# A change to a kernel

A Trainium2 kernel in raw Bass. Each change is traced through the code before it is run; then its result is given, and at the end why.

## The inputs

From the reference program:

~~~python
D_MODEL = 1024
BATCH = 1
SEQ = 2048
DEPTH = 1
N_MIXERS = 2
N_POOL_LAYERS = (DEPTH + N_MIXERS - 1) // N_MIXERS
N_LRU_LAYERS = DEPTH // N_MIXERS
N_META = 16
POOL_WINDOWS = (2, 4, 8, 16)
N_POOL_GROUPS = len(POOL_WINDOWS)
POOL_GROUP = D_MODEL // N_POOL_GROUPS
LRU_WIDTH = D_MODEL
LRU_HEADS = 4
LRU_HEAD_DIM = LRU_WIDTH // LRU_HEADS
LRU_C = 8.0
CONV_WIDTH = 4
CONV_LEFT = 1
N_DIRS = 2
N_EXPERTS = 16
CAPACITY_FACTOR = 2
D_EXPERT = 2048
RMS_EPS = 1e-6
kernel_name = "hybrid_pool_rglru_ec_moe_encoder"
_drawn_inputs = setup_inputs
def setup_inputs(seed: int = 0) -> dict:
    key = jax.random.key(seed)
    ks = jax.random.split(key, 20)
    f32 = jnp.float32
    nrm = lambda k, s: jax.random.normal(k, s, f32)
    R, H, hd = LRU_WIDTH, LRU_HEADS, LRU_HEAD_DIM
    a8 = jax.random.uniform(ks[12], (N_LRU_LAYERS, N_DIRS, R), f32, 0.9, 0.999)
    s = a8 ** (1.0 / LRU_C)
    lam = jnp.log(s) - jnp.log1p(-s)
    return {
        "x": nrm(ks[0], (BATCH, SEQ, D_MODEL)),
        "meta_tokens": nrm(ks[1], (N_META, D_MODEL)),
        "norm_mix": 1.0 + 0.02 * nrm(ks[2], (DEPTH, D_MODEL)),
        "norm_ffn": 1.0 + 0.02 * nrm(ks[3], (DEPTH, D_MODEL)),
        "norm_final": 1.0 + 0.02 * nrm(ks[4], (D_MODEL,)),
        "pool_w": nrm(ks[5], (N_POOL_LAYERS, N_POOL_GROUPS, POOL_GROUP, POOL_GROUP)) * POOL_GROUP ** -0.5,
        "pool_scale": 1.0 + 0.02 * nrm(ks[6], (N_POOL_LAYERS, D_MODEL)),
        "lru_w_in": nrm(ks[7], (N_LRU_LAYERS, D_MODEL, 2 * R)) * D_MODEL ** -0.5,
        "lru_conv_w": nrm(ks[8], (N_LRU_LAYERS, CONV_WIDTH, R)) * CONV_WIDTH ** -0.5,
        "lru_conv_b": 0.01 * nrm(ks[9], (N_LRU_LAYERS, R)),
        "lru_w_gates": nrm(ks[10], (N_LRU_LAYERS, N_DIRS, 2, H, hd, hd)) * hd ** -0.5,
        "lru_b_gates": 0.01 * nrm(ks[11], (N_LRU_LAYERS, N_DIRS, 2, H, hd)),
        "lru_lambda": lam,
        "lru_w_out": nrm(ks[13], (N_LRU_LAYERS, R, D_MODEL)) * R ** -0.5,
        "router_w": nrm(ks[14], (DEPTH, D_MODEL, N_EXPERTS)) * D_MODEL ** -0.5,
        "moe_w_gate": nrm(ks[15], (DEPTH, N_EXPERTS, D_MODEL, D_EXPERT)) * D_MODEL ** -0.5,
        "moe_w_up": nrm(ks[16], (DEPTH, N_EXPERTS, D_MODEL, D_EXPERT)) * D_MODEL ** -0.5,
        "moe_w_down": nrm(ks[17], (DEPTH, N_EXPERTS, D_EXPERT, D_MODEL)) * D_EXPERT ** -0.5,
    }
def setup_inputs(seed=0):
    import zlib
    import numpy as np
    out = dict(_drawn_inputs(seed))
    spreads = {}
    factors = {'meta_tokens': 6.924,
     'norm_mix': 3.501,
     'norm_ffn': 4.969,
     'norm_final': 2.862,
     'pool_scale': 3.45}
    for name, (base, spread) in spreads.items():
        noise = np.random.default_rng([zlib.crc32(name.encode()), seed]).standard_normal(out[name].shape)
        drawn = base * np.exp(spread * noise) if base else spread * noise
        out[name] = __import__('jax').numpy.asarray(drawn.astype(out[name].dtype))
    for name, factor in factors.items():
        out[name] = (out[name] * factor).astype(out[name].dtype)
    return out
~~~

## The kernel

This version passes the check below. Parts that the changes do not touch are left out, as marked.

~~~python
from contextlib import ExitStack
import numpy as np
import concourse.bass as bass
from concourse import mybir
D = 1024
SEQ = 2048
META = 16
T = SEQ + META
NE = 16
CAP = 2 * T // NE
F = 2048
WINDOWS = (2, 4, 8, 16)
# ... lines 13 to 15 left out
P = 128
KD = D // P
KF = F // P
HALO = 8
STEP = P - 2 * HALO
NT = -(-(T - 2 * HALO) // STEP)
LAST = T - P
NFIN = SEQ // P
NEG_SLOT = -1000.0
# ... lines 25 to 30 stand in the diff
UNITS = (float(1 << HALF_BITS), 1.0)
STEPS = tuple(tuple(unit * DIGIT ** (ROUNDS - 1 - j) for j in range(ROUNDS)) for unit in UNITS)
KEYS_V = 10
COUNT_V = 8 * 112
COUNT_A = T - COUNT_V
LEFT = CAP - 256
TOK_BLOCKS = ((0, 128), (128, 128), (256, LEFT))
SMALL_ROWS = KD * LEFT
ROW = 272
PICKED = 256 + SMALL_ROWS
# ... lines 41 to 46 left out
def constant_columns():
    cols = {}
    at = 0
    for name, n in (("pool", 3 * G * P), ("ident", P), ("tri", P), ("same_expert", P), ("first", NE),
                    ("slots", PICKED), ("reset", NE * NT), ("valid", NT), ("valid_m1", NT),
                    ("tok_hi", NT), ("tok_lo", NT), ("chunk", 1), ("fold", NE), ("far", 1), ("tok", NT), ("search", 2 * (ROUNDS + 1))):
        cols[name] = (at, at + n)
        at += n
    return cols, at
def constants():
# ... lines 57 to 61 left out
    for kind, start in enumerate((0, STEP, LAST)):
        for g, win in enumerate(WINDOWS):
# ... lines 64 to 74 left out
    put("first", k[:, None] == np.arange(NE)[None, :])
    slots = np.append(np.arange(256), 256 + np.arange(SMALL_ROWS) % LEFT)
    put("slots", np.broadcast_to(slots - SLOT0, (P, PICKED)))
    reset = np.ones((P, NE, NT))
    reset[:, :, 0] = 0
    put("reset", reset)
# ... lines 81 to 93 left out
    put("far", FAR + k)
    rank = k // NE
    search = np.zeros((P, 2, ROUNDS + 1))
    for half, steps in enumerate(STEPS):
        search[:, half, 0] = rank * steps[0] - UNITS[half] / 2
        for j, step in enumerate(steps):
            below = steps[j + 1] if j + 1 < ROUNDS else 0.0
            search[:, half, j + 1] = rank * (below - step) - step
    put("search", search)
    return a
def encoder_kernel(nc: bass.Bass, x, meta_tokens, norm_mix, norm_ffn, norm_final, pool_w, pool_scale,
# ... lines 105 to 117 left out
    list_rows = nc.dram_tensor("list_rows", [CAP, 2], i32, kind="Internal").ap()
# ... lines 119 to 123 left out
    with ctx:
        def sb(name, shape, dt, where=ctx):
            return where.enter_context(nc.sbuf_tensor(name, shape, dt))
        def sem(name):
            return ctx.enter_context(nc.semaphore(name))
# ... lines 129 to 134 left out
        slot = sb("slot", [P, 20], f32)
        vals = sb("vals", [P, 20, 5], bf16)
        slot_rows = sb("slot_rows", [P, NE, NT], i32)
# ... lines 138 to 141 left out
        far = sb("far", [P, 1], f32)
        listed = sb("listed", [P, 3, 5], f32)
        picked = sb("picked", [P, 2, NE, NT], bf16)
        tile_cum = sb("tile_cum", [P, 2, NE, NT], f32)
        need = sb("need", [P, NE], f32)
        rank = sb("rank", [P, 2, NE, NT], f32)
        chosen = sb("chosen", [P, NE, NT], f32)
        place = sb("place", [P, NE, NT], f32)
        reset = sb("reset", [P, NE * NT], f32)
        chunk = sb("chunk", [P, 1], f32)
        eps = sb("eps", [P, 1], f32)
        carrier = sb("carrier", [P, 2], f32)
        x_left = sb("x_left", [P, P], f32)
        phase12 = ExitStack()
        cst = sb("cst", [P, NCONST], f32, phase12)
        ones = sb("ones", [P, P], f32, phase12)
        ones_b = sb("ones_b", [P, P], bf16, phase12)
        tri_b = sb("tri_b", [P, P], bf16, phase12)
        phase1 = ExitStack()
        pw = sb("pw", [P, KD, GD], f32, phase1)
        pw_hi = sb("pw_hi", [P, KD, GD], f32r, phase1)
        pw_lo = sb("pw_lo", [P, KD, GD], f32r, phase1)
        nmix = sb("nmix", [P, KD], f32, phase1)
        pscale = sb("pscale", [P, D], f32, phase1)
        nffn = sb("nffn", [P, D], f32, phase1)
        rw = sb("rw", [P, KD, NE], f32, phase1)
        rw_wide = sb("rw_wide", [P, KD, QUAD], f32, phase1)
        partial = sb("partial", [P, 2, P], f32, phase1)
# ... lines 170 to 184 left out
        aff = sb("aff", [P, NT, NE], f32, phase2)
# ... lines 186 to 204 left out
        phase12.close()
        idx = sb("idx", [P, 3], i32)
        gates = sb("gates", [P, 3], f32)
        part = sb("part", [P, 3], f32)
# ... lines 209 to 213 left out
        picks = sb("picks", [P, 20, PICKED], bf16)
        x_hi = sb("x_hi", [P, KD, ROW], f32r)[:, :, 0:CAP]
        x_lo = sb("x_lo", [P, KD, ROW], f32r)[:, :, 0:CAP]
        hid_hi = sb("hid_hi", [P, KF, ROW], f32r)[:, :, 0:CAP]
        hid_lo = sb("hid_lo", [P, KF, ROW], f32r)[:, :, 0:CAP]
        silu = sb("silu", [P, 4, CAP], f32)
        hid = sb("hid", [P, 2, CAP], f32)
        x_rows = sb("x_rows", [P, 3, D], f32)
        y_t = sb("y_t", [P, KD, CAP], f32)
        y_rows = sb("y_rows", [P, 3, D], f32)
        y_left = sb("y_left", [P, KD, LEFT], f32)
        y_small = sb("y_small", [SMALL_ROWS, P], f32)
# ... lines 226 to 234 left out
        bank = ctx.enter_context(nc.psum_tensor("bank", [P, 8, 512], f32))
# ... lines 236 to 243 left out
        def key_columns(i, b):
            if b < 4:
                pieces = [(bank[:, b, :].rearrange("p (c t) -> p c t", c=4)[:, :, HALO:P - HALO],
                           key_t[:, i, 448 * b:448 * b + 448].rearrange("p (c t) -> p c t", c=4))]
            else:
                pieces = [(bank[:, 4, 0:2 * P].rearrange("p (c t) -> p c t", c=2)[:, :, HALO:P - HALO],
                           key_t[:, i, 1792:2016].rearrange("p (c t) -> p c t", c=2)),
                          (bank[:, 4, 3 * P - 40:3 * P], key_t[:, i, 2024:T])]
            if b == 0:
                pieces.append((bank[:, 0, 0:HALO], key_t[:, i, 2016:2024]))
            return pieces
        def two_banks(b):
            return bank[:, b:b + 2, :].rearrange("p a b -> p (a b)")
# ... lines 257 to 287 left out
        route_v = sem("route_v")
# ... lines 289 to 308 left out
        picked_done = sem("picked_done")
        vals_done = sem("vals_done")
        prefixed = sem("prefixed")
        split_hi = sem("split_hi")
        split_lo = sem("split_lo")
        picks_done = sem("picks_done")
        listed_ps = sem("listed_ps")
        list_v = sem("list_v")
        list_ready = sem("list_ready")
        list_kept = sem("list_kept")
        aff_saved = sem("aff_saved")
        slotted = sem("slotted")
        list_copied = sem("list_copied")
# ... lines 322 to 328 stand in the diff
        quarters = sem("quarters")
        silu_done = sem("silu_done")
        hid_done = sem("hid_done")
        hid_hi_done = sem("hid_hi_done")
        hid_lo_done = sem("hid_lo_done")
        y_t_done = sem("y_t_done")
# ... lines 335 to 345 left out
        last_setup = sem("last_setup")
        last_placed = sem("last_placed")
        last_added = sem("last_added")
        last_squared = sem("last_squared")
        last_inverted = sem("last_inverted")
        last_scaled = sem("last_scaled")
# ... lines 352 to 357 stand in the diff
        def turned_x(i):
            if i < KD // 2:
                return bank[:, 4 + i, :].rearrange("p (k t) -> p k t", k=2)
            return bank[:, 4, 0:SMALL_ROWS].rearrange("p (k t) -> p k t", k=KD)
        def x_part(x, i):
            return x[:, 2 * i:2 * i + 2, 0:256] if i < KD // 2 else x[:, :, 256:CAP]
# ... lines 364 to 370 left out
        def _(sp):
            def load_tile(t, s, rows=None):
                src = x2[ds(STEP * t - META, P), :] if rows is None else rows
                sp.dma_start(h_in[:, s, :], src).then_inc(loaded_h[s], 16)
# ... lines 375 to 389 left out
            with nc.allow_non_contiguous_dma(reason="a column"):
                sp.dma_start(far[:], consts[:, cols["far"][0]:cols["far"][1]]).then_inc(loaded_c, 16)
            sp.dma_start(reset[:], consts[:, cols["reset"][0]:cols["reset"][1]]).then_inc(loaded_c, 16)
            sp.dma_start(cst[:, POOL_COLS:], consts[:, POOL_COLS:]).then_inc(loaded_c, 16)
            sp.dma_start(nfin[:], norm_final.partition_broadcast(P)).then_inc(loaded_c, 16)
            def tile_out(i0, j, load=None):
                if isinstance(j, int):
# ... lines 397 to 415 left out
            def load_piece(view, e, c, s, down=False):
                src = view[e, :, :, c * 256:(c + 1) * 256] if not down else view
                sp.dma_start(raw[:, s, :].rearrange("p (k f) -> p k f", k=8), src).then_inc(loaded_w[s], 16)
# ... lines 419 to 423 left out
            def gate_up_pieces(e, col, at):
                for n, view in enumerate((gate_v, up_v, gate_v, up_v)):
                    sp.wait_ge(split_lo, at + 2 * n)
                    src = view[ds(e, 1), :, :, ds(col + 256 * (n // 2), 256)]
                    sp.dma_start(raw[:, n, :].rearrange("p (k f) -> p k f", k=8),
                                 src.rearrange("o p k f -> (o p) k f"))\
                      .then_inc(loaded_w[n], 16)
            def expert_pieces(n):
                with sp.Fori(1, 4) as b:
                    gate_up_pieces(n, 512 * b, QE * n + 8 * b - 6)
                for m in range(8):
                    sp.wait_ge(split_lo, QE * n + 32 + 2 * m - 6)
                    src = down_v[ds(n, 1), :, (m % 2) * 8:(m % 2) * 8 + 8, (m // 2) * 256:(m // 2) * 256 + 256]
                    sp.dma_start(raw[:, m % 4, :].rearrange("p (k f) -> p k f", k=8),
                                 src.rearrange("o p k f -> (o p) k f"))\
# ... lines 439 to 444 left out
        def _(pool):
# ... lines 446 to 448 left out
            nc.gpsimd.memset(ones_b[:], 1.0).then_inc(setup_p, 1)
            nc.gpsimd.memset(rw_wide[:], 0.0).then_inc(rw_widened, 1)
            nc.gpsimd.memset(slot[:], NEG_SLOT).then_inc(setup_p, 1)
            nc.gpsimd.memset(vals[:], 0.0).then_inc(setup_p, 1)
            nc.gpsimd.memset(listed[:], 0.0).then_inc(setup_p, 1)
# ... lines 454 to 458 left out
            nc.gpsimd.tensor_copy(tri_b[:], const("tri")).then_inc(setup_p, 1)
            nc.gpsimd.tensor_copy(iota[:], const("slots")).then_inc(setup_p, 1)
            pool.wait_ge(setup_p, 9)
            for k, name in enumerate(("tok_hi", "tok_lo")):
                nc.gpsimd.tensor_copy(vals[:, 0:NT, k], const(name)).then_inc(vals_done, 1)
            nc.gpsimd.tensor_copy(pair_now[:, :, 0], const("tok")).then_inc(list_copied, 1)
# ... lines 465 to 478 stand in the diff
                                        ALU.subtract).then_inc(split_lo, 1)
            pool.wait_ge(aff_turned, 1)
            src = aff[:, 0:NT, 0]
            pool.wait_ge(bits_split, 2)
            for c0 in range(0, NT, 4):
                c1 = min(c0 + 4, NT)
                nc.gpsimd.tensor_copy(key[:, 1, c0:c1], many_keys(1, c0, c1)).then_inc(keyed_p, 1)
            nc.gpsimd.tensor_copy(aff_kept[:].rearrange("p e c -> p c e"), aff[:, 0:NT, :]).then_inc(aff_saved, 1)
            for k in range(3):
                dst = vals[:, 0:NT, 2 + k]
                nc.gpsimd.tensor_copy(dst, src).then_inc(vals_done, 1)
                if k < 2:
                    pool.wait_ge(vals_done, 3 + 2 * k)
                    nc.gpsimd.tensor_tensor(rest[:], src, dst, ALU.subtract).then_inc(vals_done, 1)
                    pool.wait_ge(vals_done, 4 + 2 * k)
                    src = rest[:]
            def send_list(n):
                pool.wait_ge(list_copied, 2 * n + 1)
                nc.gpsimd.tensor_copy(slot_now[:], slot_rows[:, ds(n + 1, 1), :].rearrange("p a c -> p (a c)"))\
# ... lines 498 to 502 left out
                for c in range(NT):
# ... lines 504 to 506 left out
                    pool.indirect_dma_start(list_rows, bass.IndirectOffsetOnAxis(ap=slot_now[:, c:c + 1], axis=0),
                                            pair_now[:, c, :], None, bounds_check=CAP - 1, oob_is_err=False)\
# ... lines 509 to 512 left out
                with nc.allow_non_contiguous_dma(reason="a list of pairs"):
                    pool.dma_start(listed_rows[:, 0:2, :], list_rows[0:256, :].rearrange("(b p) v -> p b v", p=P))\
                        .then_inc(list_read, 16)
                    for t in range(LEFT):
                        pool.dma_start(listed_rows[t:SMALL_ROWS:LEFT, 2, :],
                                       list_rows[256 + t].partition_broadcast(KD)).then_inc(list_read, 16)
            for s in range(2):
# ... lines 520 to 527 stand in the diff
                send_list(n)
                pool.wait_ge(list_ready, 3 * n + 6)
                pool.wait_ge(carrier_set, CARRIES * n + 2 + NT)
                pool.wait_ge(x_turned, XT * n + XT)
                carry_wait()
                gather()
                pool.wait_ge(y_rows_done, 5 * n + 5)
# ... lines 535 to 538 left out
                for b in range(2):
                    pool.indirect_dma_start(h_acc, bass.IndirectOffsetOnAxis(ap=idx_now[:, b:b + 1], axis=0),
                                            y_rows[:, b, :], None, compute_op=ALU.add).then_inc(scattered, 16)
                pool.indirect_dma_start(h_chunks, bass.IndirectOffsetOnAxis(ap=idx_small[0:SMALL_ROWS, :], axis=0),
                                        y_small[:], None, compute_op=ALU.add).then_inc(scattered, 16)
            pool.wait_ge(scattered, 48 * (NE - 1))
            for b, (_, k) in enumerate(TOK_BLOCKS):
                pool.indirect_dma_start(h_rows[0:k, b, :], None, h_acc,
                                        bass.IndirectOffsetOnAxis(ap=idx[0:k, b:b + 1], axis=0))\
# ... lines 548 to 552 left out
            def invert_final(t, s, turns):
                pool.wait_ge(fin_squared, t + 1)
                nc.gpsimd.tensor_tensor(fin[:, s, 1:2], fin[:, s, 0:1], eps_sum[:, 0:1], ALU.add)\
# ... lines 556 to 566 left out
            nc.gpsimd.tensor_tensor(last_ms[:, 0], half_ss[:, 0], half_ss[:, 1], ALU.add).then_inc(last_setup, 1)
            pool.wait_ge(last_setup, 4)
            nc.gpsimd.tensor_tensor(last_ms[:, 1], last_ms[:, 0], eps_sum[:], ALU.add).then_inc(last_setup, 1)
# ... lines 570 to 574 left out
            for b, (_, k) in enumerate(TOK_BLOCKS):
# ... lines 576 to 581 left out
        def _(act):
            def root(dst, src, done):
                nc.scalar.activation(dst, src, ACT.Sqrt, bias=eps[:, 0:1], scale=1.0 / D).then_inc(done, 1)
# ... lines 585 to 595 left out
            def step(i0, j):
                def here(a):
                    return i0 + a in range(NT) or not isinstance(j, int)
# ... lines 599 to 641 left out
            def key_out(i, b):
                act.wait_ge(key_turned, 5 * i + b + 1)
                for src, dst in key_columns(i, b):
                    nc.scalar.activation(dst, src, ACT.Copy).then_inc(key_out_a, 1)
# ... lines 646 to 669 left out
            def load_final(t, s):
                nc.scalar.dma_start(x_rows[:, s, :], h_acc[ds(P * t + META, P), :]).then_inc(fin_loaded[s], 16)
# ... lines 672 to 676 left out
            def store_final(t, s):
                act.wait_ge(fin_scaled, t + 1)
                nc.scalar.dma_start(out[0, ds(P * t, P), :], x_rows[:, s, :]).then_inc(fin_stored[s], 16)
# ... lines 680 to 690 left out
            def round_x(i, done):
                act.wait_ge(x_turned, done)
# ... lines 693 to 717 left out
            def down(n, last=False):
                for q in range(16):
# ... lines 720 to 723 left out
                    if q % 4 >= 2:
# ... lines 725 to 727 left out
                        nc.scalar.activation(y_t[:, m], bank[:, m % 4, 0:CAP], ACT.Copy).then_inc(y_t_done, 1)
# ... lines 729 to 734 left out
            with act.Fori(0, NE - 1) as n:
# ... lines 736 to 740 left out
                for f in range(5):
                    act.wait_ge(y_turned, 5 * n + f + 1)
                    b_, half = f % 2, f // 2
                    if f < 4:
                        dst, src = y_rows[:, b_, half * 512:half * 512 + 512], bank[:, 4 + f, :]
                        gate = gates_now[:, b_:b_ + 1]
                    else:
                        dst, src = y_small[:], bank[0:SMALL_ROWS, 4, 0:P]
                        gate = gates_now[0:SMALL_ROWS, 2:3]
                    nc.scalar.activation(dst, src, ACT.Copy, scale=gate).then_inc(y_rows_done, 1)
# ... lines 751 to 760 left out
        def _(dve):
            nc.vector.memset(eps[:], EPS).then_inc(setup_v, 1)
            def make_band(i0, j, a):
# ... lines 764 to 770 left out
                nc.vector.tensor_scalar(band[:, s % 2, :], const("pool")[:, kind * G * P:(kind + 1) * G * P],
                                        inv1[:, s:s + 1], None, ALU.mult).then_inc(banded, 1)
            def step(i0, j):
# ... lines 774 to 777 left out
                if here(-3):
# ... lines 779 to 782 left out
                    nc.vector.tensor_copy(partial[:, s, :], bank[:, 7, s * P:(s + 1) * P]).then_inc(part_out, 1)
                if here(1):
                    s = (i0 + 1) % 2
                    dve.wait_ge(pooled_hi_done, upto(i0, j, 1))
                    nc.vector.tensor_tensor(pooled_lo[:, s, :], two_banks(0), pooled_hi[:, s, :].bitcast(f32),
                                            ALU.subtract).then_inc(pooled_lo_done, 1)
                if here(-1):
# ... lines 790 to 796 left out
                    nc.vector.scalar_tensor_tensor(out=u_out[:, s % 2, :], in0=h_mid[:, s % 2, :],
                                                   scalar=inv2[:, s:s + 1], in1=nffn[:], op0=ALU.mult,
                                                   op1=ALU.mult).then_inc(normed, 1)
                if here(0):
# ... lines 801 to 805 left out
                    nc.vector.tensor_tensor(h_mid[:, s, :], two_banks(2), h_in[:, i0 % 4, :],
                                            ALU.add).then_inc(mixed, 1)
# ... lines 808 to 810 left out
            for k in range(KD):
                g = k // 2
                nc.vector.scalar_tensor_tensor(out=pw[:, k, :], in0=pw[:, k, :], scalar=nmix[:, k:k + 1],
                                               in1=pscale[:, g * GD:(g + 1) * GD], op0=ALU.mult,
                                               op1=ALU.mult).then_inc(weights_scaled, 1)
            step(-1, 0)
            for k in range(0, KD, 4):
                dve.wait_ge(weights_hi, k // 4 + 1)
                nc.vector.tensor_tensor(pw_lo[:, k:k + 4], pw[:, k:k + 4], pw_hi[:, k:k + 4].bitcast(f32),
                                        ALU.subtract).then_inc(pw_split, 1)
# ... lines 821 to 830 left out
            def link(ins):
                chain[0] += 1
                ins.then_inc(route_v, 1)
                dve.wait_ge(route_v, chain[0])
            def over_experts(ap):
                return ap.unsqueeze(2).broadcast_to([P, NT, NE])
            def by_expert(ap):
                return ap.rearrange("p c e -> p e c")
            dve.wait_ge(setup_p, 8)
            link(nc.vector.tensor_copy(same_b[:], const("same_expert")))
            dve.wait_ge(routed, NT)
            logits = bank[:, 6, 0:NT * NE].rearrange("p (c e) -> p c e", e=NE)
            link(nc.vector.tensor_reduce(peak[:], logits, AX.X, ALU.max))
            nc.vector.tensor_tensor(lg[:], logits, over_experts(peak[:]), ALU.subtract).then_inc(shifted, 1)
            dve.wait_ge(exped, 1)
            link(nc.vector.tensor_reduce(total[:], lg[:], AX.X, ALU.add))
            link(nc.vector.reciprocal(total[:], total[:]))
            link(nc.vector.tensor_tensor(total[:], total[:], const("valid"), ALU.mult))
            link(nc.vector.tensor_tensor(lg[:], lg[:], over_experts(total[:]), ALU.mult))
            nc.vector.tensor_tensor(aff[:, 0:NT, :], lg[:], over_experts(const("valid_m1")), ALU.add)\
              .then_inc(aff_turned, 1)
            dve.wait_ge(aff_turned, 1)
            aff_bits = aff[:].bitcast(i32).rearrange("p c e -> p (c e)")
# ... lines 854 to 857 left out
            for b in range(2):
                dve.wait_ge(key_turned, b + 1)
                for src, dst in key_columns(0, b):
                    nc.vector.tensor_copy(dst, src).then_inc(key_out_v, 1)
            steps = const("search").rearrange("p (h j) -> p h j", h=2)
            def search(half, j):
                g = ROUNDS * half + j
                dve.wait_ge(cand_done, g + 1 + half)
                nc.vector.tensor_tensor(ahead[:], cand[:], steps[:, half, j + 1:j + 2], ALU.add)\
                  .then_inc(looked, 1)
                nc.vector.tensor_scalar(marks_v[:], key_t[:, half, 0:COUNT_V], cand[:, 0:1], None,
                                        ALU.is_ge, ALU.add, accum_out=count[:]).then_inc(counted, 1)
                dve.wait_ge(counted, g + 1)
                nc.vector.tensor_scalar(short[:], count[:], -1.0, CAP - 0.5 - COUNT_A / 2, ALU.mult, ALU.add)\
# ... lines 872 to 874 left out
                nc.vector.tensor_scalar(flag[:], signs[:], -0.5, short[:, 0:1], ALU.mult, ALU.is_ge)\
# ... lines 876 to 878 left out
                nc.vector.scalar_tensor_tensor(out=cand[:], in0=bank[:, 5, 0:1], scalar=STEPS[half][j],
                                               in1=ahead[:], op0=ALU.mult, op1=ALU.add).then_inc(cand_done, 1)
# ... lines 881 to 886 left out
            link(nc.vector.tensor_scalar(middle[:], cand[:], UNITS[0] / 2, None, ALU.add))
            link(nc.vector.tensor_scalar(thr_half[:, 0:1], cand[:], UNITS[0] / 2, None, ALU.add))
            dve.wait_ge(key_out_a, 11)
            for span in (slice(COUNT_V, T), slice(0, COUNT_V)):
                nc.vector.scalar_tensor_tensor(out=key_t[:, 1, span], in0=key_t[:, 0, span],
                                               scalar=middle[:, 0:1], in1=key_t[:, 1, span],
                                               op0=ALU.subtract, op1=ALU.add).then_inc(merged, 1)
# ... lines 894 to 896 left out
                search(1, j)
            dve.wait_ge(cand_done, 2 * ROUNDS + 2)
            link(nc.vector.tensor_scalar(thr_half[:, 1:2], cand[:], UNITS[1] / 2, None, ALU.add))
            link(nc.vector.tensor_tensor(thr_bits[:], thr_half[:, 0:1], thr_half[:, 1:2], ALU.bitwise_or))
            nc.vector.tensor_scalar(thr_diag[:], const("first"), thr_bits[:].bitcast(f32), None, ALU.mult)\
              .then_inc(thr_ready, 1)
# ... lines 903 to 912 stand in the diff
                es = slice(e0, e1)
                for k in range(2):
                    link(nc.vector.tensor_tensor_scan(tile_cum[:, k, es].rearrange("p e c -> p (e c)"),
                                                      reset[:, 0:n], bank[:, 2 + k, span], 0.0,
                                                      ALU.mult, ALU.add))
                for k in range(2):
                    link(nc.vector.tensor_tensor(rank[:, k, es].rearrange("p e c -> p (e c)"), bank[:, k, span],
                                                 tile_cum[:, k, es].rearrange("p e c -> p (e c)"), ALU.add))
                link(nc.vector.tensor_scalar(need[:, es], tile_cum[:, 0, es, NT - 1], -1.0, float(CAP),
                                             ALU.mult, ALU.add))
                need_b = need[:, es].unsqueeze(2).broadcast_to([P, e1 - e0, NT])
                link(nc.vector.tensor_tensor(chosen[:, es], rank[:, 1, es], need_b, ALU.is_lt))
                link(nc.vector.tensor_tensor(chosen[:, es], chosen[:, es], picked[:, 1, es], ALU.mult))
# ... lines 926 to 943 stand in the diff
                                            slot[:, c0 + c:c0 + c + 1], None,
# ... lines 945 to 967 stand in the diff
                nc.vector.tensor_copy(gates[:], listed_rows[:, :, 1].bitcast(f32)).then_inc(list_ready, 1)
            def split_rest(q, a):
                dve.wait_ge(split_hi, q + 1)
                nc.vector.tensor_tensor(w_lo[:, a % 4], quarter_view(a // 2 % 4, a % 2),
                                        w_hi[:, a % 4].bitcast(f32), ALU.subtract).then_inc(split_lo, 1)
            def rest_of_x(i, count_):
                dve.wait_ge(x_hi_done, count_)
                nc.vector.tensor_tensor(x_part(x_lo, i), turned_x(i), x_part(x_hi, i).bitcast(f32),
                                        ALU.subtract).then_inc(x_lo_done, 1)
            dve.wait_ge(vals_done, 7)
# ... lines 978 to 983 stand in the diff
            def final_tile(t, s):
                dve.wait_ge(fin_inverted, t + 1)
                nc.vector.scalar_tensor_tensor(out=x_rows[:, s, :], in0=x_rows[:, s, :],
                                               scalar=fin[:, s, 2:3],
                                               in1=nfin[:], op0=ALU.mult, op1=ALU.mult).then_inc(fin_scaled, 1)
            def gate_up(n, b, with_finals=False):
                for q in range(8):
                    fc = 2 * (q // 4) + q % 2
                    if q % 4 >= 2:
                        dve.wait_ge(quarters, QE * n + 8 * b + q + 1)
                        dve.wait_ge(silu_done, KF * n + 4 * b + fc + 1)
                        nc.vector.tensor_tensor(hid[:, fc % 2], silu[:, fc], bank[:, q % 4, 0:CAP],
                                                ALU.mult).then_inc(hid_done, 1)
                    split_rest(QE * n + 8 * b + q + 3, q + 3)
                    if q % 4 >= 2:
                        dve.wait_ge(hid_hi_done, KF * n + 4 * b + fc + 1)
                        col = ds(4 * b + fc, 1)
                        nc.vector.tensor_tensor(hid_lo[:, col], hid[:, fc % 2:fc % 2 + 1],
                                                hid_hi[:, col].bitcast(f32), ALU.subtract)\
# ... lines 1003 to 1005 left out
            with dve.Fori(0, NE - 1) as n:
                with dve.Fori(0, 4) as b:
                    gate_up(n, b)
                for q in range(16):
                    split_rest(QE * n + 32 + q + 3, q + 3)
                    if q == 0:
                        dve.wait_ge(scattered, 48 * n)
                        dve.wait_ge(y_rows_done, 5 * n)
                        dve.wait_ge(list_ready, 3 * n + 3)
                        nc.vector.tensor_copy(idx_now[:], idx[:]).then_inc(list_kept, 1)
# ... lines 1016 to 1022 left out
                nc.vector.tensor_copy(y_left[:], y_t[:, :, 256:CAP]).then_inc(y_left_done, 1)
            n = NE - 1
            gate_up(n, 0)
            dve.wait_ge(list_ready, 3 * NE)
            nc.vector.tensor_scalar(meta_far[:], idx[:], float(META), 4096.0, ALU.is_lt, ALU.mult)\
              .then_inc(last_placed, 1)
            dve.wait_ge(last_placed, 1)
            nc.vector.scalar_tensor_tensor(out=idx_out[:], in0=idx[:], scalar=-float(META), in1=meta_far[:],
                                           op0=ALU.add, op1=ALU.add).then_inc(last_placed, 1)
            nc.vector.tensor_scalar(nfin[:], nfin[:], float(D) ** 0.5, None, ALU.mult).then_inc(last_placed, 1)
# ... lines 1033 to 1035 left out
            def add_last(f):
                half, b, k = f // 3, f % 3, TOK_BLOCKS[f % 3][1]
                cols_ = slice(half * 512, half * 512 + 512)
                dve.wait_ge(y_turned, 5 * n + f + 1)
                nc.vector.scalar_tensor_tensor(out=y_rows[0:k, b, cols_], in0=bank[0:k, 4 + f % 4, :],
                                               scalar=gates[0:k, b:b + 1], in1=h_rows[0:k, b, cols_],
                                               op0=ALU.mult, op1=ALU.add).then_inc(last_added, 1)
# ... lines 1043 to 1053 left out
            for b, (_, k) in enumerate(TOK_BLOCKS):
                nc.vector.scalar_tensor_tensor(out=y_rows[0:k, b, :], in0=y_rows[0:k, b, :],
                                               scalar=last_inv[0:k, b:b + 1], in1=nfin[0:k, :],
                                               op0=ALU.mult, op1=ALU.mult).then_inc(last_scaled, 1)
        @block.tensor
        def _(pe):
            def mm(dst, lhs, rhs, start, stop):
                return nc.tensor.matmul(dst, lhs, rhs, start=start, stop=stop)
            def turn_block(dst, src):
                n = src.shape[0]
                return nc.tensor.matmul(dst, src, ident[0:n, 0:n], is_transpose=True, start=True, stop=True)
            def turn_rows(i0, j):
# ... lines 1066 to 1069 left out
                for k in range(KD):
                    last = turn_block(bank[:, 4 + k // 4, (k % 4) * P:(k % 4 + 1) * P],
                                      u_out[:, s, k * P:(k + 1) * P])
                last.then_inc(turned, 1)
            def step(i0, j):
                def here(a):
                    return i0 + a in range(NT) or not isinstance(j, int)
                tail = isinstance(j, int) and i0 >= NT
                if tail and here(-2):
                    turn_rows(i0, j)
                if here(1):
# ... lines 1081 to 1084 left out
                    for k in range(KD):
                        g = k // 2
                        last = mm(bank[:, k // 4, (k % 4) * P:(k % 4 + 1) * P], h_in[:, s, k * P:(k + 1) * P],
                                  band[:, s % 2, g * P:(g + 1) * P], True, True)
                    last.then_inc(pooled, 1)
                if here(-3):
# ... lines 1091 to 1096 left out
                    for k in range(KD):
                        quad = slice(QUAD * (k % 4), QUAD * (k % 4) + QUAD)
                        last = mm(bank[quad, 7, s * P:(s + 1) * P], rw_wide[:, k, :], u_t[:, k * P:(k + 1) * P],
                                  k < 4, k >= 4)
                    last.then_inc(part_routed, 1)
                if here(0):
# ... lines 1103 to 1108 left out
                    for g in range(G):
                        dst = bank[:, 2 + g // 2, (g % 2) * GD:(g % 2 + 1) * GD]
                        terms = [(p, w, k) for k in (2 * g, 2 * g + 1)
                                 for p, w in ((pooled_hi, pw_hi), (pooled_hi, pw_lo), (pooled_lo, pw_hi))]
                        for n, (p, w, k) in enumerate(terms):
                            last = mm(dst, p[:, s, k * P:(k + 1) * P], w[:, k, :], n == 0, n == len(terms) - 1)
                    last.then_inc(projected, 1)
                if here(-3):
                    pe.wait_ge(part_out, upto(i0, j, -3))
                    mm(bank[:, 6, ds(NE * (i0 - 3) + (BODY * NE) * j, NE)], partial[:, (i0 - 3) % 2, :],
# ... lines 1119 to 1131 left out
            for i in range(2):
# ... lines 1133 to 1135 left out
                for c in range(NT):
# ... lines 1137 to 1141 left out
                        pe.wait_ge(keyed_a, 1)
                    last = turn_block(bank[:, c // 4, (c % 4) * P:(c % 4 + 1) * P],
                                      key[:, i, c].rearrange("p r e -> p (r e)"))
                    if c % 4 == 3 or c == NT - 1:
                        last.then_inc(key_turned, 1)
            for g in range(2 * ROUNDS):
                pe.wait_ge(flagged, g + 1)
# ... lines 1149 to 1172 stand in the diff
                        last = turn_block(bank[:, 4 + i, at:at + P], x_rows[:, b, k * P:(k + 1) * P])
                last.then_inc(x_turned, 1)
            def turn_left(m):
                pe.wait_ge(x_lo_done, XT * m + 1)
                turn_block(bank[:, 4, 0:P], x_left[:]).then_inc(x_turned, 1)
            def products(dst, slot4, rhs_hi, rhs_lo, start, stop):
                for k in range(8):
                    mm(dst, w_hi[:, slot4, k], rhs_hi[:, k], start and k == 0, False)
                    mm(dst, w_hi[:, slot4, k], rhs_lo[:, k], False, False)
                    last = mm(dst, w_lo[:, slot4, k], rhs_hi[:, k], False, stop and k == 7)
# ... lines 1183 to 1191 stand in the diff
                done = KF * n + 4 * b
                for q in range(8):
                    fc = 2 * (q // 4) + q % 2
                    pe.wait_ge(split_lo, QE * n + 8 * b + q + 1)
                    pe.wait_ge(silu_done if q % 4 < 2 else hid_done, done + max(fc - 1, 0))
                    products(bank[:, q % 4, 0:CAP], q % 4, x_hi, x_lo, True, True).then_inc(quarters, 1)
            def down_quarter(n, q):
# ... lines 1199 to 1207 left out
                half = slice(0, 8) if first_half else slice(8, 16)
                products(bank[:, m % 4, 0:CAP], q % 4, hid_hi[:, half], hid_lo[:, half],
                         first_half, not first_half).then_inc(quarters, 1)
            def turn_y(n, b, half, to):
                s0, k = TOK_BLOCKS[b]
                pe.wait_ge(y_t_done, 8 * n + 4 * half + 4)
                for m in range(4):
                    last = turn_block(bank[0:k, to, m * P:(m + 1) * P], y_t[:, 4 * half + m, s0:s0 + k])
                last.then_inc(y_turned, 1)
            with pe.Fori(0, NE - 1) as n:
                with pe.Fori(0, 4) as b:
                    gate_up(n, b)
# ... lines 1220 to 1226 stand in the diff
                        turn_pair(q - 6, n + 1)
                    if q == 10:
                        turn_left(n + 1)
                pe.wait_ge(x_lo_done, XT * n + 2 * XT)
                for f in range(4):
                    turn_y(n, f % 2, f // 2, 4 + f)
                pe.wait_ge(y_rows_done, 5 * n + 1)
                pe.wait_ge(y_left_done, n + 1)
                turn_block(bank[0:SMALL_ROWS, 4, 0:P], y_left[:].rearrange("p m t -> p (m t)"))\
# ... lines 1236 to 1266 left out
~~~

## The check

Each version is built for the chip and then run in the instruction-level simulator with its race detector on. The run must end, and the outputs must be finite and agree with the reference within bounds. A version can fail by a data race, a semaphore race, a deadlock, NaN or inf, wrong values, a read of memory that it has not written, or a refusal by the build. The simulator fills memory that was never written with NaN and refuses most reads of bytes that still belong to an earlier tile.

## Change 1, to the kernel above

~~~diff
--- before.py
+++ after.py
@@ -25,6 +25,7 @@
 QUAD = 32
 FAR = 4096
 SLOT0 = CAP // 2
+SLOT_SHIFT = 1024.0
 DIGIT = 8
 ROUNDS = 5
 HALF_BITS = 3 * ROUNDS
@@ -322,7 +323,7 @@
         list_sent = sem("list_sent")
         list_read = sem("list_read")
         carrier_set = sem("carrier_set")
-        gathered = sem("gathered")
+        gathered = [sem(f"gathered{b}") for b in range(3)]
         x_turned = sem("x_turned")
         x_hi_done = sem("x_hi_done")
         x_lo_done = sem("x_lo_done")
@@ -352,6 +353,7 @@
         last_stored = sem("last_stored")
         block = ctx.enter_context(nc.Block())
         SMALL = 8
+        LIST_BANKS = (6, 7, 4)
         XT = KD // 2 + 1
         READS = 3
         CARRIES = NT + 3
@@ -465,14 +467,16 @@
             def carry_wait():
                 nc.gpsimd.tensor_tensor(carrier[:, 0:1], carrier[:, 1:2], carrier[:, 1:2], ALU.mult)\
                   .then_inc(carrier_set, 1)
-            def gather():
+            def gather(first=False):
                 for b in range(2):
                     pool.indirect_dma_start(x_rows[:, b, :], None, u_rows,
                                             bass.IndirectOffsetOnAxis(ap=idx[:, b:b + 1], axis=0))\
-                        .then_inc(gathered, 16)
+                        .then_inc(gathered[b], 16)
+                if first:
+                    pool.wait_ge(list_ready, 3)
                 pool.indirect_dma_start(x_left[0:SMALL_ROWS, :], None, u_chunks,
                                         bass.IndirectOffsetOnAxis(ap=idx_chunk[0:SMALL_ROWS, :], axis=0))\
-                    .then_inc(gathered, 16)
+                    .then_inc(gathered[2], 16)
             for a in range(3):
                 pool.wait_ge(split_hi, a + 1)
                 nc.gpsimd.tensor_tensor(w_lo[:, a], quarter_view(a // 2, a % 2), w_hi[:, a].bitcast(f32),
@@ -520,8 +524,8 @@
                 tiles = len(range(s, NT, 2))
                 pool.wait_ge(stored_u[s], 16 * tiles)
                 pool.wait_ge(stored_h[s], 16 * tiles)
-            pool.wait_ge(list_ready, 3)
-            gather()
+            pool.wait_ge(list_ready, 1)
+            gather(first=True)
             pool.wait_ge(slotted, 1)
             pool.wait_ge(aff_saved, 1)
             with pool.Fori(0, NE - 1) as n:
@@ -903,10 +907,10 @@
             dve.wait_ge(thr_spread, 1)
             link(nc.vector.tensor_copy(thr[:], bank[:, 5, 0:NE]))
             thr_b = thr[:].unsqueeze(2).broadcast_to([P, NE, NT])
-            nc.vector.tensor_tensor(picked[:, 0], by_expert(aff[:, 0:NT, :]), thr_b, ALU.is_gt)\
-              .then_inc(picked_done, 1)
-            nc.vector.tensor_tensor(picked[:, 1], by_expert(aff[:, 0:NT, :]), thr_b, ALU.is_equal)\
-              .then_inc(picked_done, 1)
+            for es in (slice(0, 1), slice(1, NE)):
+                for k, op in enumerate((ALU.is_gt, ALU.is_equal)):
+                    nc.vector.tensor_tensor(picked[:, k, es], by_expert(aff[:, 0:NT, es]), thr_b[:, es], op)\
+                      .then_inc(picked_done, 1)
             def find_slots(e0, e1):
                 n = (e1 - e0) * NT
                 span = slice(e0 * NT, e1 * NT)
@@ -926,18 +930,28 @@
                 link(nc.vector.tensor_tensor(chosen[:, es], chosen[:, es], picked[:, 0, es], ALU.add))
                 link(nc.vector.tensor_tensor(place[:, es], rank[:, 1, es], need_b, ALU.min))
                 link(nc.vector.tensor_tensor(place[:, es], place[:, es], rank[:, 0, es], ALU.add))
-                if e0 == 0:
-                    link(nc.vector.scalar_tensor_tensor(out=place[:, es], in0=place[:, es],
-                                                        scalar=-NEG_SLOT - SLOT0, in1=chosen[:, es],
-                                                        op0=ALU.add, op1=ALU.mult))
-                    link(nc.vector.tensor_scalar(slot[:, 0:NT], place[:, 0], NEG_SLOT, None, ALU.add))
-                else:
-                    link(nc.vector.scalar_tensor_tensor(out=place[:, es], in0=place[:, es], scalar=far[:, 0:1],
-                                                        in1=chosen[:, es], op0=ALU.subtract, op1=ALU.mult))
-                    nc.vector.tensor_scalar(slot_rows[:, es], place[:, es], far[:, 0:1], None, ALU.add)\
-                      .then_inc(slotted, 1)
+                link(nc.vector.scalar_tensor_tensor(out=place[:, es], in0=place[:, es], scalar=far[:, 0:1],
+                                                    in1=chosen[:, es], op0=ALU.subtract, op1=ALU.mult))
+                nc.vector.tensor_scalar(slot_rows[:, es], place[:, es], far[:, 0:1], None, ALU.add)\
+                  .then_inc(slotted, 1)
+            def find_first_slots():
+                for k in range(2):
+                    link(nc.vector.tensor_tensor_scan(tile_cum[:, k, 0], reset[:, 0:NT], bank[:, 2 + k, 0:NT], 0.0,
+                                                      ALU.mult, ALU.add))
+                link(nc.vector.tensor_tensor(rank[:, :, 0], bank[:, 0:2, 0:NT], tile_cum[:, :, 0], ALU.add))
+                link(nc.vector.tensor_scalar(need[:, 0:1], tile_cum[:, 0, 0, NT - 1:NT], -1.0, float(CAP),
+                                             ALU.mult, ALU.add))
+                link(nc.vector.scalar_tensor_tensor(out=chosen[:, 0], in0=rank[:, 1, 0], scalar=need[:, 0:1],
+                                                    in1=picked[:, 1, 0], op0=ALU.is_lt, op1=ALU.mult))
+                link(nc.vector.scalar_tensor_tensor(out=chosen[:, 0], in0=chosen[:, 0],
+                                                    scalar=-1.0 - SLOT0 / SLOT_SHIFT, in1=picked[:, 0, 0],
+                                                    op0=ALU.add, op1=ALU.add))
+                link(nc.vector.scalar_tensor_tensor(out=place[:, 0], in0=rank[:, 1, 0], scalar=need[:, 0:1],
+                                                    in1=rank[:, 0, 0], op0=ALU.min, op1=ALU.add))
+                link(nc.vector.scalar_tensor_tensor(out=slot[:, 0:NT], in0=chosen[:, 0], scalar=SLOT_SHIFT,
+                                                    in1=place[:, 0], op0=ALU.mult, op1=ALU.add))
             dve.wait_ge(prefixed, 4)
-            find_slots(0, 1)
+            find_first_slots()
             def pick(c0):
                 for c in range(5):
                     nc.vector.tensor_scalar(picks[:, ds(c0 + c, 1), :], iota[:].unsqueeze(1),
@@ -945,23 +959,27 @@
                                             ALU.is_equal).then_inc(picks_done, 1)
             def read_first_list():
                 dve.wait_ge(listed_ps, 1)
-                nc.vector.tensor_copy(listed[:, 0:2], bank[:, 6, 0:10].rearrange("p (b v) -> p b v", v=5))\
+                nc.vector.tensor_copy(listed[:, 0:2], bank[:, 6:8, 0:5]).then_inc(list_v, 1)
+                dve.wait_ge(list_v, 1)
+                nc.vector.scalar_tensor_tensor(out=idx[:, 0:2], in0=listed[:, 0:2, 0], scalar=16.0,
+                                               in1=listed[:, 0:2, 1], op0=ALU.mult, op1=ALU.add)\
+                  .then_inc(list_ready, 1)
+                nc.vector.tensor_copy(listed[0:SMALL_ROWS, 2], bank[0:SMALL_ROWS, 4, 0:5]).then_inc(list_v, 1)
+                dve.wait_ge(list_v, 2)
+                nc.vector.scalar_tensor_tensor(out=idx[:, 2:3], in0=listed[:, 2, 0:1], scalar=16.0,
+                                               in1=listed[:, 2, 1:2], op0=ALU.mult, op1=ALU.add)\
                   .then_inc(list_v, 1)
-                nc.vector.tensor_copy(listed[0:SMALL_ROWS, 2], bank[0:SMALL_ROWS, 6, 10:15]).then_inc(list_v, 1)
-                dve.wait_ge(list_v, 2)
-                nc.vector.tensor_tensor(part[:], listed[:, :, 4], listed[:, :, 3], ALU.add).then_inc(list_v, 1)
-                nc.vector.scalar_tensor_tensor(out=idx[:], in0=listed[:, :, 0], scalar=16.0,
-                                               in1=listed[:, :, 1], op0=ALU.mult, op1=ALU.add)\
-                  .then_inc(list_ready, 1)
-                dve.wait_ge(list_ready, 1)
+                dve.wait_ge(list_v, 3)
                 nc.vector.scalar_tensor_tensor(out=idx_chunk[:], in0=idx[:, 2:3], scalar=float(KD),
                                                in1=chunk[:], op0=ALU.mult, op1=ALU.add).then_inc(list_ready, 1)
-                dve.wait_ge(list_v, 3)
+                nc.vector.tensor_tensor(part[:], listed[:, :, 4], listed[:, :, 3], ALU.add).then_inc(list_v, 1)
+                dve.wait_ge(list_v, 4)
                 nc.vector.tensor_tensor(gates[:], part[:], listed[:, :, 2], ALU.add).then_inc(list_ready, 1)
             def read_list(m):
                 dve.wait_ge(list_kept, 3 * m)
                 dve.wait_ge(list_read, 16 * READS * m)
-                dve.wait_ge(gathered, 48 * m)
+                for landed in gathered:
+                    dve.wait_ge(landed, 16 * m)
                 nc.vector.tensor_copy(idx[:], listed_rows[:, :, 0]).then_inc(list_ready, 1)
                 nc.vector.scalar_tensor_tensor(out=idx_chunk[:], in0=listed_rows[:, 2, 0:1], scalar=float(KD),
                                                in1=chunk[:], op0=ALU.mult, op1=ALU.add).then_inc(list_ready, 1)
@@ -978,6 +996,7 @@
             for c0 in (0, 5, 10, 15):
                 pick(c0)
             read_first_list()
+            dve.wait_ge(prefixed, 8)
             find_slots(1, NE)
             for i in range(XT):
                 rest_of_x(i, i + 1)
@@ -1149,24 +1168,23 @@
                 mm(bank[:, 5, 0:1], same_b[:], flag[:], True, True).then_inc(summed, 1)
             pe.wait_ge(thr_ready, 1)
             mm(bank[:, 5, 0:NE], ones[:], thr_diag[:], True, True).then_inc(thr_spread, 1)
-            for k in range(2):
-                pe.wait_ge(picked_done, k + 1)
-                src = picked[:, k].rearrange("p e c -> p (e c)")
-                mm(bank[:, k, 0:NT * NE], tri_b[:], src, True, True).then_inc(prefixed, 1)
-                mm(bank[:, 2 + k, 0:NT * NE], ones_b[:], src, True, True).then_inc(prefixed, 1)
+            for i, (e0, e1) in enumerate(((0, 1), (1, NE))):
+                span = slice(e0 * NT, e1 * NT)
+                for k in range(2):
+                    pe.wait_ge(picked_done, 2 * i + k + 1)
+                    src = picked[:, k, e0:e1].rearrange("p e c -> p (e c)")
+                    mm(bank[:, 2 + k, span], ones_b[:], src, True, True).then_inc(prefixed, 1)
+                    mm(bank[:, k, span], tri_b[:], src, True, True).then_inc(prefixed, 1)
             def make_first_list():
-                for b, (s0, n) in enumerate(TOK_BLOCKS):
-                    if b == 2:
-                        n = SMALL_ROWS
-                    for c in range(NT):
-                        if b == 0 and c % 5 == 0:
-                            pe.wait_ge(picks_done, c + 5)
-                        last = mm(bank[0:n, 6, 5 * b:5 * b + 5], picks[:, c, s0:s0 + n], vals[:, c, :],
+                for c in range(NT):
+                    pe.wait_ge(picks_done, c + 1)
+                    for b, (s0, n) in enumerate(TOK_BLOCKS):
+                        if b == 2:
+                            n = SMALL_ROWS
+                        last = mm(bank[0:n, LIST_BANKS[b], 0:5], picks[:, c, s0:s0 + n], vals[:, c, :],
                                   c == 0, c == NT - 1)
                 last.then_inc(listed_ps, 1)
             def turn_pair(i, m):
-                if i == 2 and isinstance(m, int):
-                    pe.wait_ge(list_v, 2)
                 for k in (2 * i, 2 * i + 1):
                     for b in range(2):
                         at = k % 2 * 256 + b * P
@@ -1183,9 +1201,14 @@
                 return last
             pe.wait_ge(vals_done, 7)
             make_first_list()
-            pe.wait_ge(gathered, 48)
-            for i in range(KD // 2):
-                turn_pair(i, 0)
+            for b in range(2):
+                pe.wait_ge(gathered[b], 16)
+                for k in range(KD):
+                    at = k % 2 * 256 + b * P
+                    last = turn_block(bank[:, 4 + k // 2, at:at + P], x_rows[:, b, k * P:(k + 1) * P])
+                    if b == 1 and k % 2 == 1:
+                        last.then_inc(x_turned, 1)
+            pe.wait_ge(gathered[2], 16)
             turn_left(0)
             pe.wait_ge(x_lo_done, XT)
             def gate_up(n, b):
@@ -1220,7 +1243,8 @@
                 for q in range(16):
                     down_quarter(n, q)
                     if q == 7:
-                        pe.wait_ge(gathered, 48 * n + 96)
+                        for landed in gathered:
+                            pe.wait_ge(landed, 16 * n + 32)
                         turn_pair(0, n + 1)
                         turn_pair(1, n + 1)
                     if 8 <= q < 10:
~~~

### Trace

1. Hunks, in order:
- `SLOT_SHIFT = 1024.0` is new.
- `gathered` becomes three semaphores.
- `LIST_BANKS = (6, 7, 4)` is new.
- `gather(first)` waits `list_ready` 3 only before the third gather, and each gather has its own semaphore.
- Pool's first wait drops from `list_ready` 3 to 1.
- `picked` is computed in four pieces: expert 0 (gt, eq), then experts 1..15 (gt, eq).
- `find_slots` loses its `e0 == 0` branch, and `find_first_slots` is new, writing `tile_cum`, `rank`, `need`, `chosen`, `place` and `slot` for expert 0.
- `read_first_list` reads PSUM banks 6, 7 and then 4, with `list_v` now going to 4.
- `read_list` waits on the three semaphores.
- DVE waits `prefixed` 8 before `find_slots(1, NE)`.
- PE issues the prefix matmuls in two groups over banks 0..3.
- `make_first_list` loops c outermost over three banks.
- `turn_pair` loses `pe.wait_ge(list_v, 2)`.
- The first transposes run per block b, each behind `gathered[b]`.
- The loop's wait is split over the three semaphores.

2. Constants. T = 2064, CAP = 258, LEFT = 2, SMALL_ROWS = 16, SLOT0 = 129. NT = ceil(2048/112) = 19, so NT*NE = 304 columns, within one 512-column bank. XT = 5.

3. Slot arithmetic. Is `find_first_slots` the same function? `chosen` becomes (rank1 < need)*picked1 + (-1 - 129/1024) + picked0. A chosen token gives -129/1024, so `slot` = place - 129, matching `slots - SLOT0`. An unchosen one gives place - 1153, at most about 258 - 1153 = -895, below every iota value. 129/1024 is exact in fp32. Slot column 19 keeps NEG_SLOT from the memset. Values hold. Each instruction here has at most one tensor input in PSUM, and the DVE may read PSUM, so the operands are legal.

4. Semaphore counts. `list_ready` rises at idx, idx_chunk and gates: still 3 for the first list. `list_v` rises for the copy of banks 6 and 7 (1), the copy of bank 4 (2), idx column 2 (3) and part (4), and the waits 1, 2, 3, 4 follow in that order. `slotted` still rises once, because `find_slots` is called only with (1, NE). `prefixed` reaches 4 after group 0 and 8 after group 1. `gathered[b]` reaches 16 after the first gather and 16(n+2) after loop trip n, matching `16 * n + 32`; `read_list(m)` asks 16m. No cycle: Pool waits for `list_ready` 3, which needs only DVE and `make_first_list`, not a gather.

5. Unwritten bytes? `listed` is zeroed by Pool, and only rows 0..15 of column 2 are copied from bank 4, which the matmuls with n = 16 wrote. Columns 0:5 of banks 6 and 7 are written on all 128 partitions. idx column 2 is written before idx_chunk reads it, behind `list_v` 3. Closed. The idx columns 0 and 1 that the first gathers read are disjoint from column 2, which DVE writes meanwhile.

6. First-list accumulation. Three groups are open at once, now in banks 6, 7 and 4. The Trainium skill says a starting matmul clears the written-bits of its own bank, so three separate banks keep the groups apart. Closed.

7. Banks 0..3 after the split: can PE write one while DVE reads it? PE issues group 0 and raises `prefixed` to 4, then waits only for `picked_done` 3 and 4 before
`mm(bank[:, 2 + k, span], ones_b[:], src, True, True)` with span 19:304.
DVE raises `picked_done` 3 and 4 before it reaches `dve.wait_ge(prefixed, 4)`, then runs `tensor_tensor_scan(... bank[:, 2 + k, 0:NT] ...)` and the rank add over `bank[:, 0:2, 0:NT]`. Nothing makes PE's group 1 wait for these reads, and nothing makes the reads wait for `prefixed` 8, which comes only before `find_slots(1, NE)`. The columns are disjoint (0:19 against 19:304), but bank and partitions are the same.

8. Do they meet in time? `picked_done` 4 releases PE's k = 1 matmuls (bank 3, then bank 1, 285 columns each) at the same moment DVE goes on to its scans of banks 2 and 3 and the rank add over banks 0 and 1. Those follow within a few instructions, so an overlap is plausible on bank 3 or bank 1, and no wait forbids it. The Trainium skill's PSUM page says two engines on one bank and quadrant at the same time collide even at disjoint columns, and that the hardware does not arbitrate. In the earlier code all four matmuls were finished before DVE read any of these banks. This is a finding.

9. Bank 4 between the first list and the transposes. DVE raises `list_ready` to 1 after idx[:, 0:2], and only then copies `bank[0:SMALL_ROWS, 4, 0:5]`. Pool, at `list_ready` 1, starts gathers 0 and 1. PE then passes `pe.wait_ge(gathered[0], 16)` and transposes k = 0 into bank 4, columns 0:128. Does anything put DVE's copy before that? The copy raises `list_v` to 2, but PE no longer waits on `list_v`, and `gathered[0]` and `gathered[1]` descend only from `list_ready` 1. `gathered[2]` does descend from `list_ready` 3, but PE waits for it only after both blocks are turned. So the read of bank 4 and the write over the same bytes are unordered. The gather's latency makes a bad value unlikely in time, yet no semaphore chain orders the pair. Banks 6 and 7 are safe: their copy precedes `list_ready` 1.

10. Remaining places. The first `x_turned` increments come at b = 1 for odd k: 4, plus 1 from `turn_left`, making 5 = XT as before. In the loop, `turn_pair` runs after all three gathers and after `x_lo_done`. The earlier readers of banks 4 and 7 finish before `thr_ready`, as far as the printed lines show; some key and routing lines are left out.

11. Weighing. Arithmetic, counts and initialisation hold, so wrong values, deadlock and NaN are not indicated. Two unordered pairs stand. PE's group-1 prefix matmuls run against DVE's expert-0 reads in banks 0..3, which is met first. PE's transposes into bank 4 run against DVE's copy of the small list, over the same bytes. The forecast is a data race, with the PSUM bank conflict reported first if the detector works by bank, and the bank 4 pair otherwise.

Verdict before the run: it fails with a data race (chance of passing: 10 in 100).

### Result

The version failed with a data race.

~~~text
PsumBankConflict: PSUM bank conflict (core 0): PE WRITE(bank) and the earlier DVE READ(bank) both use PSUM bank 2, partitions 0-31, and nothing orders them: the earlier instruction is DVE instruction #223 and engine PE is only synchronized with DVE instructions through #221.
Prior Instruction I-2183 : DVE TensorScalarPtr wait:S[prefixed]>=4 out=[dt.float32@tile_cum_set:[[608, 128], [1, 19]]] in=[dt.float32@reset_set:[[304, 128], [1, 19]], 0, dt.float32@bank_set+1024:[[4096, 128], [1, 19]]] op0=AluOpType.mult reverse0=False op1=AluOpType.add reverse1=False apply_transpose=False is_tensor_scalar_addr=False is_scalar_tensor_tensor=True is_tensor_tensor_scan=True negate_second_output=False  update:S[route_v]++1
Current Instruction I-3501 :  PE Matmult wait:S[picked_done]>=3 out=[dt.float32@bank_set+1043:[[4096, 128], [1, 285]]] in=[dt.bfloat16@picked_set+19:[[608, 128], [1, 285]], dt.bfloat16@ones_b_set:[[128, 128], [1, 128]]] start_tensor_calc=True stop_tensor_calc=True tile_size=(128, 128) tile_position=(0, 0)  update:S[prefixed]++1
~~~

## Trying a fix

Steps 7 and 8 found this: I-3501 writes bank 2 at offset 1043 while I-2183, scanning from 1024, is unordered. `find_first_slots` must release PE's second group. Step 9's bank 4 pair needs `list_v` 2; `picks`, likely over `ones_b`, needs `prefixed` 8.

~~~diff
--- before.py
+++ after.py
@@ -325,4 +325,5 @@
         carrier_set = sem("carrier_set")
         gathered = [sem(f"gathered{b}") for b in range(3)]
+        first_ranked = sem("first_ranked")
         x_turned = sem("x_turned")
         x_hi_done = sem("x_hi_done")
@@ -939,5 +940,7 @@
                     link(nc.vector.tensor_tensor_scan(tile_cum[:, k, 0], reset[:, 0:NT], bank[:, 2 + k, 0:NT], 0.0,
                                                       ALU.mult, ALU.add))
-                link(nc.vector.tensor_tensor(rank[:, :, 0], bank[:, 0:2, 0:NT], tile_cum[:, :, 0], ALU.add))
+                nc.vector.tensor_tensor(rank[:, :, 0], bank[:, 0:2, 0:NT], tile_cum[:, :, 0], ALU.add)\
+                  .then_inc(first_ranked, 1)
+                dve.wait_ge(first_ranked, 1)
                 link(nc.vector.tensor_scalar(need[:, 0:1], tile_cum[:, 0, 0, NT - 1:NT], -1.0, float(CAP),
                                              ALU.mult, ALU.add))
@@ -994,8 +997,8 @@
                                         ALU.subtract).then_inc(x_lo_done, 1)
             dve.wait_ge(vals_done, 7)
+            dve.wait_ge(prefixed, 8)
             for c0 in (0, 5, 10, 15):
                 pick(c0)
             read_first_list()
-            dve.wait_ge(prefixed, 8)
             find_slots(1, NE)
             for i in range(XT):
@@ -1171,4 +1174,6 @@
             for i, (e0, e1) in enumerate(((0, 1), (1, NE))):
                 span = slice(e0 * NT, e1 * NT)
+                if i == 1:
+                    pe.wait_ge(first_ranked, 1)
                 for k in range(2):
                     pe.wait_ge(picked_done, 2 * i + k + 1)
@@ -1202,4 +1207,5 @@
             pe.wait_ge(vals_done, 7)
             make_first_list()
+            pe.wait_ge(list_v, 2)
             for b in range(2):
                 pe.wait_ge(gathered[b], 16)
~~~

The rank add follows both completed scans, so `first_ranked` covers every expert-0 read of banks 0 to 3. `list_v` 2 covers the small-list copy before bank 4 is reused. No cycle appears: the rank add needs only `prefixed` 4, and the second group needs no picks. The early `prefixed` 8 also closes the likely SBUF overlap. Left-out lines, one extra semaphore and a hidden race elsewhere are the remaining risks. Chance of passing: 87 in 100.

The patched version passed the check.

The passing run confirms that the reported conflict is gone. The patch was not run on a chip, and no run tested the `list_v` or `prefixed` hunk alone. It cures the fault by real order. It gives up the overlap of PE's second group with DVE's scans and rank add, and holds all picks behind that group. The overlap of `picks` with `ones_b` rests on left-out allocations and stays likely. No other printed place needs mending.

## Why change 1 failed

The deciding rule is the one on the Trainium skill's PSUM page: engines conflict by bank and quadrant, even at disjoint columns. The kernel before the change finished all four prefix matmuls before DVE read their results, behind `prefixed` 4.

On a chip the hardware does not arbitrate; overlapping accesses raise an error and can corrupt the read. That is harm whenever they coincide (not run).

The trace in hindsight. Steps 7 and 8 decided it, and they hold, though the message is on bank 2, where step 8 dwelt on banks 3 and 1.

Step 9's second fault, bank 4, follows from the code. In the patched version `pe.wait_ge(list_v, 2)` orders the transposes after the DVE copy. The failure of that pair was not run.

Missed: `ones_b` and `tri_b` stand in `phase12`, and `picks` is allocated after `phase12.close()`. In the failing version DVE's picks are not ordered after group 1's reads of those operands, so a third race is likely. The patched version waits for `prefixed` 8 before the first pick. Step 10 leaned on left-out lines for earlier readers of banks 4 and 7.

To carry over. When one batch of PSUM work is split so that a reader starts after the first part, check that the later part writes other banks or other 32-partition quadrants, not just other columns, or waits for the reader, and that its SBUF operands are not overwritten while it runs, now that the wait which covered the whole batch covers only its first part.
